# A change to a kernel

A Trainium2 kernel in raw Bass. Each change is traced through the code before it is run; then its result is given, and at the end why.

## The inputs

From the reference program:

~~~python
D_MODEL = 1024
BATCH = 1
SEQ = 1024
DEPTH = 1
ATT_HEADS = 8
HEAD_DIM = 64
D_ATT = ATT_HEADS * HEAD_DIM
Q_BLOCK = 128
ATT_SCALE = HEAD_DIM ** -0.5
FORGET_BIAS_MEAN = 2.0
D_CONV = 256
CONV_WIDTH = 31
POOL_WINDOWS = (2, 4, 8, 16)
N_POOL = len(POOL_WINDOWS)
POOL_GROUP = 64
D_POOL = N_POOL * POOL_GROUP
D_MIX = D_ATT + D_CONV + D_POOL
D_IN = 3 * D_ATT + ATT_HEADS + 2 * D_CONV + D_POOL
D_FF = 2816
FFN_CONV_WIDTH = 3
EPS = 1e-6
NEG = -1e30
DA_HEADS = 4
DA_QK = DA_HEADS * 2 * HEAD_DIM
DA_V = DA_HEADS * 2 * HEAD_DIM
NA_HEADS = 8
NA_W = NA_HEADS * HEAD_DIM
GRID_W = 64
NA_ROWS = 8
NA_COLS = 16
D_FF_2 = int(math.ceil(8 * D_MODEL / 3 / 256) * 256)
IN_COLS = 2 * DA_QK + DA_V + 3 * NA_W + 2 * D_MODEL
NEG_2 = -1e30
_drawn_inputs = setup_inputs
def setup_inputs(seed=0):
    out = dict(first_inputs(seed))
    for name, value in second_inputs(seed + 1).items():
        if name != "x":
            out[name + "_2"] = value
    return out
def setup_inputs(seed=0):
    import zlib
    import numpy as np
    out = dict(_drawn_inputs(seed))
    spreads = {}
    factors = {'norm1_g': 2.802,
     'q_norm_g': 8.0,
     'k_norm_g': 8.0,
     'conv_ln_g': 12.213,
     'conv_ln_b': 11.513,
     'norm2_g': 3.092,
     'lambda_q1_2': 8.0,
     'subln_w_2': 23.155,
     'rpb_2': 25.915,
     'post_mix_w_2': 19.899,
     'pre_ffn_w_2': 13.922,
     'post_ffn_w_2': 27.422,
     'conv_dw_b': 4.28}
    for name, (base, spread) in spreads.items():
        noise = np.random.default_rng([zlib.crc32(name.encode()), seed]).standard_normal(out[name].shape)
        drawn = base * np.exp(spread * noise) if base else spread * noise
        out[name] = __import__('jax').numpy.asarray(drawn.astype(out[name].dtype))
    for name, factor in factors.items():
        out[name] = (out[name] * factor).astype(out[name].dtype)
    return out
~~~

## The kernel

This version passes the check below. Parts that the changes do not touch are left out, as marked.

~~~python
from collections import namedtuple
from contextlib import ExitStack
import numpy as np
import concourse.bass as bass
from concourse import mybir
F32 = mybir.dt.float32
F32R = mybir.dt.float32r
ALU = mybir.AluOpType
ACT = mybir.ActivationFunctionType
P = 128
NTOK = 1024
NT = 8
# ... lines 13 to 18 left out
TOP = 229344
# ... lines 20 to 31 left out
def f32(ap):
    return ap.bitcast(F32)
# ... lines 34 to 44 left out
def weight_tiles():
# ... lines 46 to 61 left out
    t += [("wb", n, 512) for n in range(NT)]
# ... lines 63 to 72 left out
TILE = {(name, key): s for s, (name, key, _) in enumerate(TILES)}
# ... lines 74 to 90 left out
def low_engines():
    count = {"d": 0, "p": 0}
    g0, wb0 = TILE["w2in", ("g", 0)], TILE["wb", 0]
    for s in range(len(TILES)):
        on = "p" if 1 <= s <= TILE["wout", 0] or g0 < s <= wb0 else "d"
# ... lines 96 to 98 left out
SEMAPHORES = """
    aev apo bev bh bl bqs brc brn brv brw bsph bspl bsq bst bvt cc cuc cum dcst dcum dev dg0 dg1 dinv dld0 dld1
    dld2 dld3 dnck0 dnck1 dpl0 dpl1 dqs0 dqs1 dsp0 dsp1 dsp2 dsp3 dstk0 dstk1 dstk2 dsum dtab0 dtab1 dum dx2
    dya0 dya1 dyw0 dyw1 ex fad fga fgz fmu foD foP fsc fy g2a g2s gem gh gl gtc gtm gts hlh hll hp idr kone lae
    lam lnc2 lnm lnq lnrc lnrow lnsq lnst lnt lny mhl mtr mx mxh mxl nm nrb nrc nrow nsq nst pa ph pl po ps pt
    pta ptd pv pwh pwl pwo qmr qn qrc qrow qsq qsqrt qst raw0 raw1 sc sig step tad tap tex tpv tr tsc tyc ucn
    ucv uev uh ul umul usl vone vt wba wbe wbh wbl wev wh wlD wlP wsm wya x3a x3h x3l x3m xacc xh xl xs ya yn
# ... lines 106 to 111 left out
    def then_inc(self, sem, n=1):
        self.ins.then_inc(sem, n)
        self.queue.counted(sem, n)
class Queue:
    def __init__(self, e):
        self.e, self.met, self.count, self.own = e, {}, {}, None
    def wait_ge(self, sem, n):
        if n > 0 and self.met.get(id(sem), 0) < n:
            self.met[id(sem)] = n
            self.e.wait_ge(sem, n)
# ... lines 122 to 127 left out
    def act(self, out, in_, func, **kw):
        return Issued(self, self.e.activation(out, in_, func, **kw))
    def tt(self, out, a, b, op):
        return Issued(self, self.e.tensor_tensor(out, a, b, op))
# ... lines 132 to 169 left out
class Program:
    def __init__(self, nc, io, ctx):
        self.nc, self.io, self.S = nc, io, Sems(*[ctx.enter_context(nc.semaphore("s_" + n)) for n in SEMAPHORES])
# ... lines 173 to 185 left out
        self.Ah = [self.AH[:, k, :] for k in range(NT)]
        self.Al = [self.AL[:, k, :] for k in range(NT)]
# ... lines 188 to 254 left out
        self.GH = [self.UH1[:, k, :] for k in range(NU)] + self.Ah[6:8]
        self.GL = [self.UL1[:, k, :] for k in range(NU)] + self.Al[6:8]
# ... lines 257 to 277 left out
        last = Area(nc, tab_lo, TOP)
        mid = Area(nc, va_lo, pt_hi)
        self.tabS = [last.get("tabS", [P, 1664]), mid.get("tabS", [P, 1664])]
        self.mcN = last.get("mc", [P, 128], F32R)
# ... lines 282 to 295 left out
        self.MH = w.get("MH", [P, NT, NTOK], F32R)
        self.ML = w.get("ML", [P, NT, NTOK], F32R)
        mark = w.at
        w.at = lo + 76 * 1024
        self.ga = [w.get("ga", [P, NTOK]) for _ in range(8)]
# ... lines 301 to 332 left out
    def w_low(self, q, s):
        w = TILES[s][2]
        q.wait_ge(self.S.wh, s + 1)
        q.tt(self.wl[:, s % 2, 0:w], self.raw[:, s % 2, 0:w], f32(self.wh[:, s % 2, 0:w]), ALU.subtract).then_inc(
# ... lines 337 to 340 left out
    def half_product(self, q, s, hi, lo, nk, half, b, m=P, ready=None, ks=None, first=True, last=True):
        h, l = self.w_ready(q, s)
        out, c = self.bank(b)[0:m, :], HALF[half]
        ks = list(range(nk)) if ks is None else ks
        for k in ks:
            if ready:
                ready(k)
            ws = slice(k * m, k * m + m)
            q.mm(out, h[:, ws], hi[k][:, c], first and k == ks[0], False)
            q.mm(out, h[:, ws], lo[k][:, c], False, False)
            t = q.mm(out, l[:, ws], hi[k][:, c], False, last and k == ks[-1])
        if last:
            t.then_inc(self.S.gem)
            assert q.count[id(self.S.gem)] == GEM[s, half if (s, half) in GEM else 0]
    def product(self, q, s, hi, lo, nk, pr, m=P, ready=None, ks=None):
        for half in range(2):
            self.half_product(q, s, hi, lo, nk, half, 2 * pr + half, m, ready, ks)
# ... lines 358 to 452 left out
    def pe_a(self, q):
        S = self.S
        q.wait_ge(S.dcst, 32)
        def win(name, m=P):
            self.a_free(q, name)
            self.product(q, self.a_tile(name), self.Ah, self.Al, 8, self.a_pair(name), m, lambda k: q.wait_ge(S.xl, k + 1))
# ... lines 459 to 512 left out
        for kc in range(4):
            self.value_part(q, 0, kc, (self.Ah, self.Al), 0, free0, TILE["wv", (0, kc)])
        for kc in range(4):
# ... lines 516 to 540 left out
            self.value_part(q, 1, kc, (self.Ah, self.Al), 4, free1, TILE["wv", (1, kc)],
# ... lines 542 to 544 left out
        for n in range(2):
# ... lines 546 to 550 left out
            self.product(q, TILE["pw", n], [x[0][:, :] for x in self.HL1], [x[1][:, :] for x in self.HL1], 2, n)
    def act_a(self, q):
        S = self.S
# ... lines 554 to 556 left out
        for k in range(NT):
            x = self.xin[k % 3][:, :]
            q.wait_ge(self.dld(k % 3), 16 * (k // 3 + 1))
            q.act(self.Ah[k], x, ACT.Copy, scale=self.V("g1", k)).then_inc(S.xh)
# ... lines 561 to 670 left out
        for n in range(2):
            q.wait_ge(S.gem, GEM_END[wv + 7])
            q.act(self.Ah[6 + n], self.pout[n][:, :], ACT.Copy).then_inc(S.mxh)
        for n in range(2):
# ... lines 675 to 679 left out
            q.act(self.Ah[4 + n], self.cacc[n][:, :], ACT.Copy).then_inc(S.mxh)
    def dve_a(self, q):
        S = self.S
        q.wait_ge(S.dcst, 32)
        for k in range(NT):
            x = self.xin[k % 3][:, :]
            q.wait_ge(S.xh, k + 1)
            q.stt(self.Al[k], x, self.V("g1", k), f32(self.Ah[k]), ALU.mult, ALU.subtract).then_inc(S.xl)
# ... lines 688 to 694 left out
        q.tt(self.pwl[:, :], self.pwr[:, :], f32(self.pwh[:, :]), ALU.subtract).then_inc(S.pwl)
# ... lines 696 to 731 left out
        def pool_tile(i):
# ... lines 733 to 744 left out
            for b, p0, p1 in ((v, 0, 64), (u, 64, 128)):
# ... lines 746 to 749 left out
                q.stt(self.T1[i][p0:p1, :], b[p0:p1, 16:], self.cst[p0:p1, C_IW + i:C_IW + i + 1],
                      self.T1[2][p0:p1, :], ALU.mult, ALU.subtract).then_inc(S.pt)
        def low(b, n, src):
            q.wait_ge(S.hlh, n)
            q.tt(self.HL1[b][1][:, :], src, f32(self.HL1[b][0][:, :]), ALU.subtract).then_inc(S.hll)
        def first(n):
# ... lines 756 to 777 left out
        first(0)
# ... lines 779 to 789 left out
        first(1)
        second(0)
        taps(self.TAPS["k0"], 31)
        first(2)
# ... lines 794 to 797 left out
        first(3)
        taps(self.TAPS["k1"], 62)
        for n in range(4, 8):
            first(n)
# ... lines 802 to 823 left out
        for n in range(4):
# ... lines 825 to 827 left out
            q.tt(self.Al[t], src[:, :], f32(self.Ah[t]), ALU.subtract).then_inc(S.mxl)
# ... lines 829 to 831 left out
        S = self.S
# ... lines 833 to 844 left out
        after = {7: [0], 8: [1], 9: [2], 12: [3], 13: [4], 14: [5], 15: [6, 7]}
# ... lines 846 to 857 left out
        S = self.S
# ... lines 859 to 887 left out
        S = self.S
# ... lines 889 to 905 left out
        S = self.S
# ... lines 907 to 911 left out
        S = self.S
# ... lines 913 to 919 left out
    def max_halves(self, q, h):
        S = self.S
# ... lines 922 to 927 left out
        q.tt(self.mc[:, 96:104], m, f32(self.mc[:, 64:72]), ALU.subtract).then_inc(S.mhl)
    def max_rows(self, q, h):
        S = self.S
# ... lines 931 to 937 left out
    def pe_att1(self, q):
        S = self.S
        def step(n):
            h, kb = n // 8, self.KB1[n % 8]
            qt, kh, kl, qm = self.stk1[h % 3]
            ks = slice(kb * 128, kb * 128 + 128)
# ... lines 944 to 947 left out
            for c in range(kb // 4, 2):
                at = slice(max(kb * 128, c * 512), c * 512 + 512)
                out = self.pair(n % 2)[:, at]
                q.mm(out, kh[:, ks], qt[:, at], True, False)
                i = q.mm(out, kl[:, ks], qm[:, at], False, c > kb // 4)
                if c == kb // 4:
                    i = q.mm(self.pair(n % 2)[:, ks], self.maskR[:, :], self.idR[:, :], False, True)
# ... lines 955 to 977 left out
    def act_att1(self, q):
        S = self.S
# ... lines 980 to 986 left out
        def taken(h):
            q.wait_ge(S.tpv, 8 * h + 8)
            q.wait_ge(S.mxl, 2)
# ... lines 990 to 993 left out
        def high(tl):
            q.wait_ge(S.yn, 2 * tl + 2)
            q.act(self.Ah[tl], self.YT1[:, :], ACT.Copy).then_inc(S.mxh)
# ... lines 997 to 1006 left out
    def dve_att1(self, q):
        S = self.S
# ... lines 1009 to 1013 left out
        def share(h):
            a = 64 * (h % 2)
            q.wait_ge(S.dinv, 32 * h + 32)
            q.wait_ge(S.tyc, h + 1)
            q.wait_ge(S.mxl, 4 + h // 2)
            q.tt(self.YT1[a:a + 64, :], self.YS[h % 2][a:a + 64, :], self.RBc[a:a + 64, :], ALU.mult).then_inc(S.yn)
        def mixed(tl):
            q.wait_ge(S.mxh, 5 + tl)
            q.tt(self.Al[tl], self.YT1[:, :], f32(self.Ah[tl]), ALU.subtract).then_inc(S.mxl)
        for n in range(64):
            h, s = n // 8, n % 8
            for u in self.units_at(n):
                self.maxes(q, u)
            if s == 2 and h >= 2:
                share(h - 2)
            if n >= 28 and n % 16 == 12:
                mixed((n - 28) // 16)
            if s == 5:
                if h < 7:
                    self.max_halves(q, h + 1)
                if h:
                    inverse(h - 1)
            if s == 6 and h < 7:
                self.max_rows(q, h + 1)
        self.w_low(q, TILE["wout", 1])
        share(6)
        inverse(7)
        share(7)
        mixed(3)
    def pool_att1(self, q):
        S = self.S
        q.wait_ge(S.gem, GEM_END[TILE["pw", 1]])
        q.memset(f32(self.stk1[2][2][:, :]), 1.0).then_inc(S.kone)
        for h in range(8):
            a = 64 * (h % 2)
            row = 64 - h % 2
            q.wait_ge(S.tyc, h + 1)
            q.dma(self.io["s_sum"][h:h + 1, :], self.YS[h % 2][row:row + 1, :]).then_inc(S.dsum, 16)
            q.wait_ge(S.dsum, 32 * h + 16)
            q.wait_ge(S.yrc, h)
            q.wait_ge(S.mxl, 4)
            q.dma(self.scol8[:, 0:8], self.io["s_sum"][h:h + 1, :].rearrange("o (p c) -> (o p) c", c=8)).then_inc(S.dsum, 16)
            q.wait_ge(S.yrc, h + 1)
            q.wait_ge(S.dinv, 32 * h)
            q.dma(self.io["s_inv"][h:h + 1, :].rearrange("o (p c) -> (o p) c", c=8), self.scol8[:, 8:16]).then_inc(S.dinv, 16)
            q.wait_ge(S.dinv, 32 * h + 16)
            q.wait_ge(S.yn, h - 1)
            q.dma(self.RBc[a:a + 64, :], self.io["s_inv"][h:h + 1, :].to_broadcast([64, NTOK])).then_inc(S.dinv, 16)
    def att1_head(self, q, h):
        S = self.S
        q.wait_ge(S.dcum, 16)
        q.wait_ge(S.mx, 8 * (h - 1))
        q.dma(self.nck[h % 2][:, :], self.io["s_cum"][h:h + 1, :].to_broadcast([P, NTOK])).then_inc(
            (S.dnck0, S.dnck1)[h % 2], 16)
        q.wait_ge(S.dpl0, 32 * (h // 2 + 1))
        q.wait_ge(S.dpl1, 32 * (h // 2 + 1))
        q.wait_ge(S.kone, min(h, 2) + 1)
        if h == 2:
            q.wait_ge(S.mxl, 4)
        q.wait_ge(S.tsc, 8 * (h - 2))
        q.wait_ge(S.sc, 8 * (h - 2))
        qt, kh, kl, qm = self.stk1[h % 3]
        sem = (S.dstk0, S.dstk1, S.dstk2)[h % 3]
        t, r = h // 2, 64 * (h % 2)
        rr = slice(r, r + 64)
        q.dma(qt[0:64, :], self.io["s_q"][t, 0, rr, :]).then_inc(sem, 16)
        q.dma(qt[64:128, :], self.io["s_q"][t, 1, rr, :]).then_inc(sem, 16)
        q.dma(kh[0:64, :], self.io["s_k"][t, 0, rr, :]).then_inc(sem, 16)
        q.dma(kh[64:128, :], self.io["s_k"][t, 0, rr, :]).then_inc(sem, 16)
        q.dma(kl[0:64, :], self.io["s_k"][t, 1, rr, :]).then_inc(sem, 16)
        q.dma(qm[0:64, :], self.io["s_q"][t, 0, rr, :]).then_inc(sem, 16)
    def sp_att1(self, q):
        for h in range(2, 8):
            self.att1_head(q, h)
    def pe_out1(self, q):
        S = self.S
        s = TILE["wout", 0]
        order = [6, 7, 4, 5, 0, 1, 2, 3]
        def ready(k):
            q.wait_ge(S.mxl, order.index(k) + 1)
# ... lines 1094 to 1103 stand in the diff
    def act_out1(self, q):
        S = self.S
        s = TILE["wout", 0]
        def into(n):
            q.act(self.GH[n], self.XR[:, n, :], ACT.Copy, scale=self.V("g2", n)).then_inc(S.gh)
        for n in range(NT):
            if n:
                self.w_high(q, s + n + 1)
            q.wait_ge(S.wev, n + 1)
            if n < 6:
                into(n)
            if n == 0:
                q.act(self.acc2[:, :], self.XR[:, n, :], ACT.Square).then_inc(S.g2s)
            else:
                q.wait_ge(S.g2a, n - 2)
                q.act(self.sq2[n % 2][:, :], self.XR[:, n, :], ACT.Square).then_inc(S.g2s)
        q.wait_ge(S.gem, GEM_END[s + 7])
        into(6)
        into(7)
    def dve_out1(self, q):
        S = self.S
        s = TILE["wout", 0]
        def into(n):
            q.wait_ge(S.gh, n + 1)
            q.stt(self.GL[n], self.XR[:, n, :], self.V("g2", n), f32(self.GH[n]), ALU.mult, ALU.subtract).then_inc(S.gl)
        for n in range(NT):
            if n:
                self.w_low(q, s + n + 1)
            q.wait_ge(S.gem, GEM[s + n, 1])
            q.wait_ge(self.dld(n % 2), 48 + 16 * (n // 2 + 1))
            q.tt(self.XR[:, n, :], self.pair(n % 2), self.xin2[n % 2][:, :], ALU.add).then_inc(S.wev)
            if n < 6:
                into(n)
            if n == 7:
                q.wait_ge(S.g2s, 8)
                q.wait_ge(S.g2a, 6)
                q.tt(self.acc2[:, :], self.acc2[:, :], self.sq2[1][:, :], ALU.add).then_inc(S.g2a)
        into(6)
        into(7)
    def pool_out1(self, q):
        S = self.S
        for n in range(1, 7):
            q.wait_ge(S.g2s, n + 1)
            q.wait_ge(S.g2a, n - 1)
            q.tt(self.acc2[:, :], self.acc2[:, :], self.sq2[n % 2][:, :], ALU.add).then_inc(S.g2a)
    def sp_out1(self, q):
        S = self.S
        for n in range(NT):
            q.wait_ge(S.mxl, 8)
            q.wait_ge(S.wev, n - 1)
            q.dma(self.xin2[n % 2][:, :], self.io["xT"][n, :, :]).then_inc(self.dld(n % 2), 16)
            self.w_load(q, TILE["wout", 3] + n)
    STEPS1 = [(part, i) for kind, i in ffn_order() for part in
              (("g", "v") if kind == "up" else [("d", n) for n in range(NT)])]
    CHUNK = [c for c, (j0, j1) in enumerate(CH) for _ in range(j0, j1)]
    @staticmethod
    def f_tile(name, step, names):
        part, i = step
        return TILE[names[0], (part, i)] if isinstance(part, str) else TILE[names[1], (i, part[1])]
    def f1_tile(self, step):
        return self.f_tile(None, step, ("up", "down"))
    def f1_evac(self, x):
        ups = sum(isinstance(p, str) for p, _ in self.STEPS1[:x + 1])
        if isinstance(self.STEPS1[x][0], str):
            return self.S.uev, ups
        return self.S.dev, x + 1 - ups
    def u_slot_free(self, q, j, name, first):
        q.wait_ge(self.S.gem, GEM_END[TILE[name, (self.CHUNK[j - 6], 7)]] if j >= 6 else first)
    def pe_ff1(self, q):
        S = self.S
        for x, step in enumerate(self.STEPS1):
            part, i = step
            if x < 2:
                q.wait_ge(S.wev, 7 + x)
            else:
                q.wait_ge(*self.f1_evac(x - 2))
            s = self.f1_tile(step)
            if isinstance(part, str):
                self.product(q, s, self.GH, self.GL, 8, x % 2, P, lambda k: q.wait_ge(S.gl, k + 1))
            else:
                j0, j1 = CH[i]
                self.product(q, s, [self.Ah[j % NU] for j in range(j0, j1)], [self.Al[j % NU] for j in range(j0, j1)],
# ... lines 1186 to 1190 left out
    def act_ff1(self, q):
        S = self.S
        def evac(x):
# ... lines 1194 to 1204 left out
            elif part == "v":
# ... lines 1206 to 1211 left out
                q.act(self.Ah[i % NU], self.cv1[1][:, :], ACT.Copy).then_inc(S.uh)
# ... lines 1213 to 1222 left out
        def into(n):
            a = ORDER2[n]
            q.wait_ge(S.gem, GEM_END[TILE["up", ("v", 21)]] if a > 3 else GEM_END[TILE["down", (4, 7)]])
            q.act(self.Ah[a], self.XR[:, n, :], ACT.Copy, scale=self.V("pre", n)).then_inc(S.ph)
# ... lines 1227 to 1233 left out
    def dve_ff1(self, q):
        S = self.S
# ... lines 1236 to 1250 left out
        def into(n):
            a = ORDER2[n]
            q.wait_ge(S.ph, n + 1)
            q.stt(self.Al[a], self.XR[:, n, :], self.V("pre", n), f32(self.Ah[a]), ALU.mult, ALU.subtract).then_inc(S.pl)
        def evac(x):
# ... lines 1256 to 1260 left out
            elif part == "v":
# ... lines 1262 to 1267 left out
                q.tt(self.Al[i % NU], cv, f32(self.Ah[i % NU]), ALU.subtract).then_inc(S.ul)
# ... lines 1269 to 1288 left out
        S = self.S
# ... lines 1290 to 1303 left out
    def pe_proj2(self, q):
        S = self.S
        Bh, Bl = [self.Ah[a] for a in ORDER2], [self.Al[a] for a in ORDER2]
        for n, key in enumerate(self.PROJ2):
# ... lines 1308 to 1310 left out
            self.product(q, TILE["w2in", key], Bh, Bl, 8, n % 2, P, lambda k: q.wait_ge(S.pl, k + 1))
# ... lines 1312 to 1323 left out
        S = self.S
# ... lines 1325 to 1350 left out
    def dve_proj2(self, q):
        S = self.S
        for n, key in enumerate(self.PROJ2):
# ... lines 1354 to 1364 left out
            q.tt(self.HL2[b][1][:, :], self.T2[b][:, :], f32(self.HL2[b][0][:, :]), ALU.subtract).then_inc(S.bl)
# ... lines 1366 to 1377 left out
        q.tt(self.lt[:, 4:5], self.lt[:, 3:4], self.lt[:, 2:3], ALU.subtract).then_inc(S.lam)
# ... lines 1379 to 1381 left out
        S = self.S
# ... lines 1383 to 1389 left out
        S = self.S
# ... lines 1391 to 1402 left out
    def gate_steps(self, q, u, k0, k1):
        S = self.S
        n, half = u // 2, u % 2
# ... lines 1406 to 1409 left out
        for k in range(k0, k1):
            ws, a = slice(k * P, k * P + P), ORDER2[k]
            q.mm(self.bank(7), h[:, ws], self.Ah[a][:, HALF[half]], k == 0, False)
            q.mm(self.bank(7), h[:, ws], self.Al[a][:, HALF[half]], False, False)
            i = q.mm(self.bank(7), l[:, ws], self.Ah[a][:, HALF[half]], False, k == 7)
# ... lines 1415 to 1418 left out
        S = self.S
# ... lines 1420 to 1454 left out
        S = self.S
# ... lines 1456 to 1496 left out
        S = self.S
# ... lines 1498 to 1535 left out
        S = self.S
# ... lines 1537 to 1553 left out
        S = self.S
# ... lines 1555 to 1610 left out
        S = self.S
# ... lines 1612 to 1623 left out
        S = self.S
        q.wait_ge((S.dstk0, S.dstk1, S.dstk2)[h % 3], (576, 576, 384)[h % 3] + 96 * (h // 3) + (64 if part == 1 else 96))
    def na_km(self, q, h):
        S = self.S
# ... lines 1628 to 1639 left out
        S = self.S
        q.wait_ge((S.dtab0, S.dtab1)[h % 2], (64 if h % 2 == 0 else 0) + 32 * (h // 2) + 16 * part)
    def na_tab(self, q, h):
        S = self.S
# ... lines 1644 to 1649 left out
    def na_tab_keys(self, q, h):
        S = self.S
# ... lines 1652 to 1654 left out
        q.wait_ge(S.tad, 12 * (h - 1))
# ... lines 1656 to 1660 left out
    def pe_na(self, q):
        S = self.S
# ... lines 1663 to 1685 left out
        def step(n):
# ... lines 1687 to 1692 left out
            q.wait_ge(S.tad, n - 2)
            at, ks = slice(c * 512 + cols.start, c * 512 + cols.stop), slice(kb * 128, kb * 128 + 128)
            out = self.bank(n % 3)[:, cols]
            q.mm(out, kh[:, ks], qt[:, at], True, False)
            q.mm(out, kl[:, ks], qm[:, at], False, True).then_inc(S.tsc)
# ... lines 1698 to 1708 left out
        def branch(place):
            for part, a, b in places[place]:
# ... lines 1711 to 1726 left out
                if part == "wa":
# ... lines 1728 to 1732 left out
                    q.wait_ge(S.wsm, a)
                    ws = slice(k * P, k * P + P)
                    q.mm(self.bank(3), h[:, ws], self.Ah[k][:, HALF[half]], k == 0, False)
                    q.mm(self.bank(3), h[:, ws], self.Al[k][:, HALF[half]], False, False)
                    i = q.mm(self.bank(3), l[:, ws], self.Ah[k][:, HALF[half]], False, k == 3)
# ... lines 1738 to 1761 left out
    def act_na(self, q):
        S = self.S
        places = self.branch_places()
        def exps(n):
            x = self.XT[n % 4][:, self.na_step(n)[3]]
            q.wait_ge(S.tad, n + 1)
# ... lines 1768 to 1776 left out
        def high(tl):
            q.wait_ge(S.yn, 8 + 2 * tl + 2)
            q.act(self.Ah[4 + tl], self.RBN[:, :], ACT.Copy).then_inc(S.mxh)
        def branch(place):
            for part, a, b in places[place]:
# ... lines 1782 to 1791 left out
                if part == "split":
                    q.wait_ge(S.brn, 2 * a + 2)
                    q.act(self.Ah[a], yb[:, :], ACT.Copy).then_inc(S.bsph)
# ... lines 1795 to 1809 left out
    def dve_na(self, q):
        S = self.S
# ... lines 1812 to 1821 left out
        def halves(g):
# ... lines 1823 to 1829 left out
            q.tt(self.mcN[:, 96 + c:100 + c], m, f32(self.mcN[:, 64 + c:68 + c]), ALU.subtract).then_inc(S.mhl)
# ... lines 1831 to 1841 left out
        def add(n):
# ... lines 1843 to 1850 left out
            q.tt(self.XT[n % 4][:, cols], self.bank(n % 3)[:, cols], self.tabT[h % 2][:, t0:t0 + cols.stop - cols.start],
                 ALU.add).then_inc(S.tad)
# ... lines 1853 to 1862 left out
        def mixed(tl):
            q.wait_ge(S.mxh, 9 + tl)
            q.tt(self.Al[4 + tl], self.RBN[:, :], f32(self.Ah[4 + tl]), ALU.subtract).then_inc(S.mxl)
        def branch(place):
            for part, a, b in places[place]:
# ... lines 1868 to 1882 left out
                if part == "split":
                    q.wait_ge(S.bsph, a + 1)
                    q.tt(self.Al[a], yb[:, :], f32(self.Ah[a]), ALU.subtract).then_inc(S.bspl)
                if part == "wa" and b == 3:
# ... lines 1887 to 1889 left out
                    q.tt(self.gab[half], self.bank(3), self.gab[half], ALU.mult).then_inc(S.wsm)
# ... lines 1891 to 1900 left out
        for n in range(96):
# ... lines 1902 to 1914 left out
            if n >= 38 and n % 24 == 14:
                mixed((n - 38) // 24)
# ... lines 1917 to 1921 left out
        mixed(3)
    def pool_na(self, q):
        S = self.S
# ... lines 1925 to 1930 left out
            q.wait_ge(S.dsum, 32 * (8 + h) + 16)
            q.dma(self.scolN[:, 0:8], self.io["s_sum"][h:h + 1, :].rearrange("o (p c) -> (o p) c", c=8)).then_inc(S.dsum, 16)
        def inverses(h):
            a = 64 * (h % 2)
            q.wait_ge(S.yrc, 8 + h + 1)
            q.wait_ge(S.dinv, 32 * (8 + h))
            q.dma(self.io["s_inv"][h:h + 1, :].rearrange("o (p c) -> (o p) c", c=8), self.scolN[:, 8:16]).then_inc(S.dinv, 16)
            q.wait_ge(S.dinv, 32 * (8 + h) + 16)
            q.wait_ge(S.mxl, 8 + h // 2)
            q.wait_ge(S.pv, 16)
            q.dma(self.RBN[a:a + 64, :], self.io["s_inv"][h:h + 1, :].to_broadcast([64, NTOK])).then_inc(S.dinv, 16)
        def branch(place):
            for part, a, b in places[place]:
                if part == "wa":
                    n, half, k = a // 2, a % 2, b
                    if half == 0 and k == 2:
                        self.w_low(q, TILE["wa", n] + 1)
                    if k == 3:
                        q.wait_ge(S.wsm, a + 1)
                        q.dma(self.io["s_yaw"][n, :, HALF[half]], self.gab[half]).then_inc((S.dyw0, S.dyw1)[half], 16)
        for n in range(96):
            branch(2 * n)
            if n >= 15 and n % 12 == 3:
                sums((n - 15) // 12)
            if n >= 19 and n % 12 == 7:
                inverses((n - 19) // 12)
            branch(2 * n + 1)
        branch(192)
        sums(7)
        inverses(7)
    def sp_na(self, q):
        S = self.S
        places = self.branch_places()
        def y_load(h):
            q.wait_ge(S.dya0, 32 * (h + 1))
            q.wait_ge(S.dya1, 32 * (h + 1))
            q.wait_ge(S.gtm, 32)
            q.wait_ge(S.pv, 16)
            q.wait_ge(S.bspl, h - 1)
            q.dma(self.yba[h % 2][:, :], self.io["s_ya"][h, :, :]).then_inc((S.dsp0, S.dsp1)[h % 2], 16)
        def g_load(v):
            n, half = v // 2, v % 2
            q.wait_ge((S.dg0, S.dg1)[n % 2], 128)
            q.wait_ge(S.bspl, 4)
            q.wait_ge((S.dyw0, S.dyw1)[half], 16 * n)
            q.dma(self.gab[half], self.io["s_g"][n, :, HALF[half]]).then_inc((S.dsp0, S.dsp1)[half], 16)
        def branch(place):
            for part, a, b in places[place]:
                if part == "split":
                    if a < 2:
                        y_load(a + 2)
                    if a == 3:
                        g_load(0)
                        g_load(1)
                if part == "wa":
                    n, half, k = a // 2, a % 2, b
                    if half == 0 and k == 2:
                        self.w_load(q, TILE["wa", n] + 3)
                    if k == 3 and a + 2 < 16:
                        g_load(a + 2)
        self.na_tab_keys(q, 0)
        self.na_tab(q, 1)
        y_load(0)
        y_load(1)
        for n in range(96):
            h, r = n // 12, n % 12
            if r == 1 and h < 7:
                self.na_km(q, h + 1)
                if h < 6:
                    self.na_qk(q, h + 2)
            if r == 2 and h < 7:
                self.na_tab_keys(q, h + 1)
                if h < 6:
                    self.na_tab(q, h + 2)
            branch(2 * n)
            branch(2 * n + 1)
        branch(192)
    LD = [112, 112, 32, 0, 176, 176, 0, 0]
    def load8(self, i):
        S = self.S
# ... lines 2011 to 2030 stand in the diff
            self.w_low(q, TILE["wb", n] + 1)
            sem, base = self.load8(4 + i)
            q.wait_ge(S.gem, GEM[TILE["wb", n], 1])
            q.wait_ge(sem, base + 16 * (n // 4 + 1))
            q.tt(b, self.pair(n % 2), b, ALU.mult).then_inc(S.wbe)
            if n == 7:
                sem, base = self.load8(i)
                q.wait_ge(sem, base + 32)
# ... lines 2039 to 2046 stand in the diff
            i = n % 4
            sem, base = self.load8(i)
            q.wait_ge(S.wbe, n + 1)
            q.wait_ge(sem, base + 16 * (n // 4 + 1))
            q.tt(self.ga[2 * i][:, :], self.ga[2 * i][:, :], self.ga[2 * i + 1][:, :], ALU.add).then_inc(S.wba)
    def sp_wb(self, q):
        S = self.S
        def load(n):
# ... lines 2055 to 2062 stand in the diff
            q.dma(self.ga[2 * i + 1][:, :], self.io["s_g"][8 + n, :, :]).then_inc(self.load8(4 + i)[0], 16)
        for n in range(3):
            load(n)
        for n in range(NT):
            self.w_load(q, TILE["wb", n] + 3)
            if n + 3 < NT:
                load(n + 3)
    def pe_out2(self, q):
        S = self.S
        mh, ml = [self.MH[:, k, :] for k in range(NT)], [self.ML[:, k, :] for k in range(NT)]
        g0, u0 = TILE["gu", ("g", 0)], TILE["gu", ("u", 0)]
        for half in range(2):
            for n in range(NT):
                x = 8 * half + n
                q.wait_ge(S.wbe, 8)
                q.wait_ge(S.ps, 8 + x - 3)
                self.half_product(q, TILE["w2out", (half, n)], mh, ml, 8, half, (x + 1) % 4, P,
                                  lambda k: q.wait_ge(S.wbl, k + 1))
                if x == 8:
                    q.wait_ge(S.pa, 14)
                    q.wait_ge(S.mx, 192)
                    self.norm_stats(q, 4, self.acc3, 0, 4)
                    self.norm_rows(q, 4, self.rcols[:, 8:12], 0, 4)
        q.wait_ge(S.x3l, 8)
        q.wait_ge(S.ps, 24)
        self.half_product(q, g0, self.Ah, self.Al, 8, 0, 0)
        q.wait_ge(S.pa, 21)
        self.norm_stats(q, 5, self.acc3, 4, 8)
        self.norm_rows(q, 5, self.rcols[:, 12:16], 4, 8)
        self.half_product(q, u0, self.Ah, self.Al, 8, 0, 2)
        self.half_product(q, g0, self.Ah, self.Al, 8, 1, 1, P, lambda k: q.wait_ge(S.x3l, 9 + k))
        self.half_product(q, u0, self.Ah, self.Al, 8, 1, 3)
    def act_out2(self, q):
        S = self.S
        def scales(half):
            self.norm_sqrt(q, 4 + half, 4)
            q.wait_ge(S.nrow, 4 + half)
            q.act(self.RB2[:, HALF[half]], self.bank(4 + half), ACT.Copy).then_inc(S.nrb)
        def x3(n, half):
            c = HALF[half]
            q.wait_ge(S.x3a, 8 * half + n + 1)
            q.act(self.Ah[n][:, c], self.YA[:, n, c], ACT.Copy, scale=self.V("preff", n)).then_inc(S.x3h)
            if n == 0:
                q.wait_ge(S.nst, 4 + half)
                q.act(self.acc3[:, c], self.YA[:, n, c], ACT.Square).then_inc(S.xs)
            else:
                q.wait_ge(S.xacc, 7 + 7 * half + n - 2)
                q.act(self.sq3[n % 2][:, c], self.YA[:, n, c], ACT.Square).then_inc(S.xs)
        for half in range(2):
            c = HALF[half]
            for n in range(NT):
                x = 8 * half + n
                s = TILE["w2out", (half, n)]
                b = self.bank((x + 1) % 4)
                self.w_high(q, s + 1)
                q.wait_ge(S.gem, GEM[s, 0])
                q.wait_ge(S.wbl, 8)
                q.act(self.YA[:, n, c], b, ACT.Copy, scale=self.V("post", n)).then_inc(S.wya)
                if n == 0:
                    q.act(self.acc3[:, c], b, ACT.Square).then_inc(S.ps)
                else:
                    q.wait_ge(S.pa, 7 + 7 * half + n - 2)
                    q.act(self.sq3[n % 2][:, c], b, ACT.Square).then_inc(S.ps)
                if x == 8:
                    scales(0)
                elif half and n <= 4:
                    x3(2 * n - 2, 0)
                    x3(2 * n - 1, 0)
        self.w_high(q, TILE["gu", ("u", 0)])
        scales(1)
        for n in range(NT):
            x3(n, 1)
        self.w_high(q, TILE["gu", ("g", 1)])
    def dve_out2(self, q):
        S = self.S
        def mult(n, half):
            c = HALF[half]
            q.wait_ge(S.nrb, 4 + half)
            q.wait_ge(S.wya, 8 * half + n + 1)
            q.tt(self.YA[:, n, c], self.YA[:, n, c], self.RB2[:, c], ALU.mult).then_inc(S.x3m)
        def x3(n, half):
# ... lines 2144 to 2151 left out
            q.tt(y, y, f32(self.Al[n])[:, c], ALU.add).then_inc(S.x3a)
            q.wait_ge(S.x3h, 8 * half + n + 1)
            q.stt(self.Al[n][:, c], y, self.V("preff", n), f32(self.Ah[n])[:, c], ALU.mult, ALU.subtract).then_inc(S.x3l)
# ... lines 2155 to 2158 left out
        for half in range(2):
# ... lines 2160 to 2178 left out
        S = self.S
# ... lines 2180 to 2184 left out
        for half in range(2):
# ... lines 2186 to 2198 left out
        S = self.S
        return (S.dstk0, S.dstk1, S.dtab0, S.dtab1)[n % 4], (864, 864, 192, 128)[n % 4]
    def sp_out2(self, q):
        S = self.S
# ... lines 2203 to 2206 left out
        q.wait_ge(S.gem, GEM_END[TILE["wb", 7]])
        q.wait_ge(S.dx2, 128)
        for n in range(NT):
            q.dma(self.Al[n], self.io["s_x"][n, :, :]).then_inc(self.load8(n)[0], 16)
        for half in range(2):
# ... lines 2212 to 2226 left out
        S = self.S
# ... lines 2228 to 2237 left out
    def pe_ff2(self, q):
        S = self.S
# ... lines 2240 to 2242 left out
        for x, step in enumerate(self.STEPS2):
# ... lines 2244 to 2248 left out
            if isinstance(part, str):
                self.product(q, s, self.Ah, self.Al, 8, x % 2)
            else:
                j0, j1 = CH[i]
                hi, lo = self.u2(j0, j1)
                self.product(q, s, hi, lo, j1 - j0, x % 2, P, lambda k: q.wait_ge(S.ul, 22 + j0 + k + 1))
        j0, j1 = CH[4]
        hi, lo = self.u2(j0, j1)
        for x, (half, n) in enumerate(self.LAST):
            q.wait_ge(S.uev, 88)
            q.wait_ge(S.fad, x - 3)
            self.half_product(q, TILE["down2", (4, half, n)], hi, lo, j1 - j0, half, (x + 1) % 4, P,
# ... lines 2261 to 2268 left out
    def act_ff2(self, q):
        S = self.S
# ... lines 2271 to 2285 left out
        def last(x):
# ... lines 2287 to 2311 left out
        for x in range(16):
            if x < 15:
                self.w_high(q, TILE["down2", (4,) + self.LAST[x]] + 1)
            if x:
                last(x - 1)
            if x == 8:
                scales(0)
        last(15)
        scales(1)
    def dve_ff2(self, q):
        S = self.S
        def evac(x):
# ... lines 2324 to 2329 left out
            elif part == "u":
# ... lines 2331 to 2338 left out
                q.tt(self.UL2[:, i % NU, :], cv, f32(self.UH2[:, i % NU, :]), ALU.subtract).then_inc(S.ul)
# ... lines 2340 to 2345 left out
        def final(ns, half):
# ... lines 2347 to 2351 left out
            for n in ns:
                if n % 2:
# ... lines 2354 to 2356 left out
                    q.tt(self.YA[:, n, c], self.YA[:, n, c], f32(self.Al[n])[:, c], ALU.add).then_inc(S.foD)
        def last(x):
# ... lines 2359 to 2377 left out
        for x in range(16):
            if x < 15:
                self.w_low(q, TILE["down2", (4,) + self.LAST[x]] + 1)
            if x:
                last(x - 1)
            if x == 8:
                self.norm_recip(q, 7, self.rcols[:, 8:12], 4)
        last(15)
        self.norm_recip(q, 8, self.rcols[:, 12:16], 4)
        final(range(NT), 1)
    def pool_ff2(self, q):
        S = self.S
        def final(ns, half):
            c = HALF[half]
            for n in ns:
                if n % 2 == 0:
# ... lines 2394 to 2396 left out
                    q.tt(self.YA[:, n, c], self.YA[:, n, c], f32(self.Al[n])[:, c], ALU.add).then_inc(S.foP)
        for half, n in self.LAST:
# ... lines 2399 to 2406 left out
    def sp_ff2(self, q):
        S = self.S
# ... lines 2409 to 2415 left out
        for x, s in enumerate(tiles[-16:]):
# ... lines 2417 to 2419 left out
            if half == 0:
# ... lines 2421 to 2423 left out
                q.dma(self.Al[n], self.io["s_x3"][n, :, :]).then_inc(self.load8(n)[0], 16)
# ... lines 2425 to 2435 left out
    def act(self, e):
        q = Queue(e)
        for part in (self.act_a, self.act_att1, self.act_out1, self.act_ff1, self.act_proj2, self.act_att2, self.act_na,
                     self.act_wb, self.act_out2, self.act_ff2):
            part(q)
# ... lines 2441 to 2499 left out
def layout(i):
# ... lines 2501 to 2550 left out
    stages("wb", [(n, cols(i["w_branch_b_2"][0], n)) for n in range(NT)])
# ... lines 2552 to 2609 left out
    for half in range(2):
# ... lines 2611 to 2634 left out
~~~

## The check

Each version is built for the chip and then run in the instruction-level simulator with its race detector on. The run must end, and the outputs must be finite and agree with the reference within bounds. A version can fail by a data race, a semaphore race, a deadlock, NaN or inf, wrong values, a read of memory that it has not written, or a refusal by the build. The simulator fills memory that was never written with NaN and refuses most reads of bytes that still belong to an earlier tile.

## Change 1, to the kernel above

~~~diff
--- before.py
+++ after.py
@@ -1094,10 +1094,10 @@
         for n in range(2):
             q.wait_ge(S.tex, 63 + n)
             for half in range(2):
-                self.half_product(q, s + n, self.Ah, self.Al, 8, half, 2 * n + half, P, ready, order[0:7], True, False)
+                self.half_product(q, s + n, self.Ah, self.Al, 8, half, 2 * n + half, P, ready, order[:(7, 4)[n]], True, False)
         for n in range(2):
             for half in range(2):
-                self.half_product(q, s + n, self.Ah, self.Al, 8, half, 2 * n + half, P, ready, order[7:], False, True)
+                self.half_product(q, s + n, self.Ah, self.Al, 8, half, 2 * n + half, P, ready, order[(7, 4)[n]:], False, True)
         for n in range(2, NT):
             q.wait_ge(S.wev, n - 1)
             self.product(q, s + n, self.Ah, self.Al, 8, n % 2, P, None, order)
@@ -2011,20 +2011,36 @@
         return (S.dld0, S.dld1, S.dld2, S.dld3, S.dsp0, S.dsp1, S.dsp2, S.dsp3)[i], self.LD[i]
     def pe_wb(self, q):
         S = self.S
-        for n in range(NT):
-            if n < 2:
-                q.wait_ge(S.tad, 96)
-                q.wait_ge(S.wsm, 16 * n)
+        s = TILE["wb", 0]
+        def piece(n, half, ks, first, last):
+            self.half_product(q, s + n, self.Ah[4:8], self.Al[4:8], 4, half, 2 * n + half, P,
+                              lambda k: q.wait_ge(S.mxl, 9 + k), ks, first, last)
+        q.wait_ge(S.tad, 96)
+        for n in range(2):
+            q.wait_ge(S.wsm, 16 * n)
+            for half in range(2):
+                piece(n, half, ([0, 1, 2], [0, 1])[n], True, False)
+        for n in range(2):
+            for half in range(2):
+                piece(n, half, ([3], [2, 3])[n], False, True)
+        for n in range(2, NT):
             q.wait_ge(S.wbe, n - 1)
-            self.product(q, TILE["wb", n], self.Ah[4:8], self.Al[4:8], 4, n % 2, P, lambda k: q.wait_ge(S.mxl, 9 + k))
+            self.product(q, s + n, self.Ah[4:8], self.Al[4:8], 4, n % 2)
     def act_wb(self, q):
         S = self.S
+        def mixed(n):
+            q.wait_ge(S.wba, n + 1)
+            q.act(self.MH[:, n, :], self.ga[2 * (n % 4)][:, :], ACT.Copy).then_inc(S.wbh)
         for n in range(NT):
             self.w_high(q, TILE["wb", n] + 1)
-            q.wait_ge(S.wba, n + 1)
-            q.act(self.MH[:, n, :], self.ga[2 * (n % 4)][:, :], ACT.Copy).then_inc(S.wbh)
+            if n:
+                mixed(n - 1)
+        mixed(7)
     def dve_wb(self, q):
         S = self.S
+        def mixed(n):
+            q.wait_ge(S.wbh, n + 1)
+            q.tt(self.ML[:, n, :], self.ga[2 * (n % 4)][:, :], f32(self.MH[:, n, :]), ALU.subtract).then_inc(S.wbl)
         for n in range(NT):
             i = n % 4
             a, b = self.ga[2 * i][:, :], self.ga[2 * i + 1][:, :]
@@ -2039,8 +2055,9 @@
                 q.wait_ge(S.wba, 7)
                 q.wait_own()
                 q.tt(a, a, b, ALU.add).then_inc(S.wba)
-            q.wait_ge(S.wbh, n + 1)
-            q.tt(self.ML[:, n, :], a, f32(self.MH[:, n, :]), ALU.subtract).then_inc(S.wbl)
+            if n:
+                mixed(n - 1)
+        mixed(7)
     def pool_wb(self, q):
         S = self.S
         for n in range(7):
@@ -2055,8 +2072,9 @@
             i = n % 4
             q.wait_ge(S.tpv, 160)
             q.wait_ge(S.mx, 192)
-            q.wait_ge(S.dyw0, 128)
-            q.wait_ge(S.dyw1, 128)
+            q.wait_ge(S.wsm, 16)
+            q.wait_ge(S.dyw0, 16 * (n + 1))
+            q.wait_ge(S.dyw1, 16 * (n + 1))
             q.wait_ge(S.wbl, n - 3)
             q.dma(self.ga[2 * i][:, :], self.io["s_yaw"][n, :, :]).then_inc(self.load8(i)[0], 16)
             q.wait_ge((S.dg0, S.dg1)[n % 2], 128)
~~~

### Trace

**Step 1. The hunks.**
- `pe_out1`: for n=1 the prefix shrinks from 7 entries of `order` to 4 and the suffix grows to 4. Banks 0–3, `mxl`, `gem`, weight tiles wout 0 and 1.
- `pe_wb`: wb 0 and wb 1 are split into an opening and a closing piece each, on banks `2 * n + half`. For n ≥ 2 the product loses its `ready` waits. `tad`, `wsm`, `mxl`, `wbe`, `gem`.
- `act_wb`: the copy into `MH[n]` moves one iteration later, with a trailing `mixed(7)`. `wba`, `wbh`.
- `dve_wb`: the subtraction into `ML[n]` moves likewise. `wbh`, `wbl`.
- `sp_wb`: the waits on 128 for `dyw0`/`dyw1` become `16 * (n + 1)`, and `wsm` 16 is added.

**Step 2. `pe_out1`.** `order` is [6,7,4,5,0,1,2,3]. For n=0 the pieces are seven entries and [3]; for n=1 they are [6,7,4,5] and [0,1,2,3]. Each k appears once per n. `ready(k)` waits `mxl >= order.index(k) + 1`: 1..7 for n=0, 1..4 for n=1 (already met), then 8 for k=3 of n=0, so 5..8 for n=1 are met. No operand is read early. The start flag is `first and k == ks[0]`, given only in the opening pieces; the closing pieces pass `first=False`. The Trainium skill's PSUM page says a `first_mm` clears the bits of its own 2 KiB bank on the quadrants written. Four open groups sit in four banks, so none clears another's bits. `gem` rises only in closing pieces, in the order (0,0), (0,1), (1,0), (1,1), as before. This hunk leaves the sums complete.

**Step 3. `pe_wb` operands and flags.** `self.Ah[4:8]` is indexed by k in 0..3. n=0 takes [0,1,2] then [3]; n=1 takes [0,1] then [2,3]. The callback waits `mxl >= 9 + k`. In `dve_na`, `mixed(tl)` writes `Al[4 + tl]` after waiting `mxh` 9+tl, and is the increment that brings `mxl` to 9+tl. So k=0..2 wait 9..11, and [3] of n=0 waits 12. Are the products n ≥ 2, now without `ready`, protected? They follow the wait for 12 on the same queue, so all eight operands are complete.

**Step 4. `pe_wb` banks.** Scores used `bank(n % 3)`, banks 0–2, read by the additions that raise `tad`; `tad` 96 precedes the first piece. Bank 3 held the wa products, read by the multiply that raises `wsm`; n=1 waits `wsm` 16 before its first matmul on banks 2 and 3. For n=2, `wbe` 1 frees pair 0; for n=7, `wbe` 6 frees pair 1 from n=5. The evacuation waits `GEM[TILE["wb", n], 1]`, met only after both closing pieces. The `gem` order is still (0,0),(0,1),(1,0),(1,1), so the assert in `half_product` sees the same counts. No open bank is read.

**Step 5. Can the interleaving hang?** PE now needs wb 1's high and low parts before wb 0 closes. The low part comes from `dve_wb` n=0, `self.w_low(q, TILE["wb", n] + 1)`, first thing after `mixed(3)` of `dve_na`. The high part is the first act of `act_wb`. `wl` has two slots, so wb 1 displaces wa 7, finished before `wsm` 16, not wb 0. `mixed(3)` depends on heads and normalisation, whose matmuls precede `pe_wb`. The slot waits inside `w_high` and `w_ready` are left out; two consecutive tiles being open is what `pe_out1` already uses in the printed code. wb 2's parts come in iteration 1, after `wbe` 1, which needs wb 0 closed; PE closes it without needing wb 2. No cycle.

**Step 6. The delayed ACT and DVE work.** ACT runs high(1), high(2), mixed(0), high(3), mixed(1), …, high of w2out 0, mixed(6), mixed(7). DVE at n=1 runs low(2), multiply 1, mixed(0).
- DVE mixed(0) waits `wbh` 1; ACT needs `wba` 1; Pool needs `wbe` 1, raised by DVE at n=0. Closed.
- Middle, n=4: DVE low(5) needs high(5), behind ACT mixed(2), which needs `wba` 3, hence `wbe` 3 from DVE n=2. Closed.
- Last: DVE at n=7 waits `wba` 7, adds (`wba` 8), then mixed(6) and mixed(7). ACT mixed(7) waits `wba` 8, already issued. Closed.

SP interleaves: `load(n)` waits `wbl` n−3. `load(4)` waits `wbl` 1, raised by DVE at n=1; DVE at n=1 needs loads 0 and 1 only. `load(7)` waits `wbl` 4, raised at n=4, which needs `load(4)`. `w_load` of wb j+3 sits behind `load(j+2)`, waiting `wbl` j−1, raised at n=j−1. Progress holds.

**Step 7. Reuse of `ga`.** `load(4)` overwrites `ga[0]` and `ga[1]`. `wbl` 1 means mixed(0) has finished reading `ga[0]`; that follows `wbh` 1 and `wba` 1, so ACT's and Pool's reads are done too. `mixed` uses `2 * (n % 4)`, the same index as the former `a`. For n=7 the DVE's own addition reaches mixed(7) through `wba` 8, ACT, `wbh` 8, a real completion path.

**Step 8. The relaxed store waits.** `load(n)` reads `s_yaw[n]`, both halves. Pool stores unit a = 2n+half with +16 on the half's semaphore, so store n brings it to 16(n+1). Could a later store's partial increments meet that value? The DMA page of the Trainium skill warns of exactly this for two transfers in flight on one semaphore. Here `g_load(v)` waits `dyw >= 16 * n` before refilling `gab[half]`; the multiply that raises `wsm` follows, then the store. So store n+1 of a half is issued only after store n finished. The value is unambiguous.

**Step 9. What else did 128 order?** `load8(4 + i)` uses `dsp0..dsp3`, and `dsp0`/`dsp1` also count the `g_load`s. An early `ga` load there could mix with the last `g_load`. `wsm` 16 means all sixteen multiplies consumed their gates, so those counts are settled at base 176. The added wait restores that.

Do `ga`, `MH` or `ML` share bytes with `gab`? Store 7 of each half may still read `gab` while `load(0)` writes, since `wsm` 16 does not cover the store's read. `ga` starts at `lo + 76 * 1024`, 12 KiB past the end of `ML`; `gab`'s place is left out. `g_load` waits `bspl` 4, which suggests that it shares with `yba`, not with `ga`. The printed lines do not settle it and show no overlap.

**Step 10. After the stage.** `pe_out2` waits `wbe` 8 and `wbl` k+1; ACT's first copy into `YA` waits `wbl` 8. These increments still number eight. Multiply 7 needs `load(7)`, which waits 128 on both store semaphores, so everything behind `wbe` 8 follows every store.

**Step 11. Weighing.** No printed line shows a fault. The riskiest new access is `load(0)` writing `ga` while the last stores are in flight: its DRAM read is closed by `16 * (n + 1)` with the serialised stores, its semaphore by `wsm` 16. The only remaining exposure is an unseen overlap with `gab`, which would be a data race. The forecast is a pass.

Verdict before the run: it passes the check (chance of passing: 82 in 100).

### Result

The version passed the check. It also gave the right result on a Trainium2 chip.

## Why change 1 passed

A near version failed with a semaphore race:

~~~text
SemaphoreRace: SP (I-921) increments semaphore 134:s_dsp0 from 176 to 192 and is not ordered after DVE (I-6470)'s wait for it >= 176, which can be met by SP (I-913) (incremented it to 176) and also by this update: on hardware the wait may pass after either.
~~~

From that version to this one:

~~~diff
--- before.py
+++ after.py
@@ -2073,4 +2073,5 @@
             q.wait_ge(S.tpv, 160)
             q.wait_ge(S.mx, 192)
+            q.wait_ge(S.wsm, 16)
             q.wait_ge(S.dyw0, 16 * (n + 1))
             q.wait_ge(S.dyw1, 16 * (n + 1))
~~~

The riskiest place is the relaxed wait in `sp_wb`. SP has already waited `16 * n` = 112 on `dyw0` and `dyw1` to issue its last two `g_load`s. So `16 * (n + 1)` adds nothing until `load(7)`.

`load8(4)` is `dsp0` with base 176, and half 0's gate loads use `dsp0` too: two `y_load`s and eight `g_load`s add 160 to an earlier 16. The load of `ga[1]` in `load(0)` then raises it to 192.

Without `q.wait_ge(S.wsm, 16)`, nothing orders that increment after the DVE's wait for 176, or after the increments which that wait counted. The message says so: SP I-921 (176 to 192) against DVE I-6470, which SP I-913 should meet. I-913 is likely `g_load(14)`, I-921 likely that `ga[1]` load. The DVE wait likely belongs to the unit-14 multiply, whose wait line is not printed.

`wsm` 16 comes after that multiply, so the wait has passed. The earlier 128 on `dyw0` gave the same order, because the last store waits `wsm` a + 1.

The rule comes from the message. The DMA page of the Trainium skill supports it for the chip: increments of two transfers in flight on one semaphore can fill a count early. The near version on a chip: not run.

The trace in hindsight. The forecast was right. Step 9 decided it: it asked what else 128 ordered, found `dsp0`/`dsp1` shared between gate loads and `ga` loads, and closed that with `wsm` 16 at base 176. The near version's message confirms this. Step 5 is wrong in one detail: it puts both of wb 2's parts after `wbe` 1, but in the printed lines only the low part, on DVE, follows it; `act_wb` now issues high(2) before `mixed(0)`, as step 6 itself lists. Its conclusion stands, since PE closes wb 0 without either part. Step 8 holds; recounted, its wait is already met for n up to 6, since SP waited 112 earlier. Steps 5 and 9 rested partly on left-out lines: the slot waits in `w_ready` and `w_high`, and the places of `gab` and of `MH`'s start. The result settles the first doubt for this run and shows no race between `ga` and `gab` in the checker; the chip run gave the right result.

To carry over. When a wait on a store's completion is relaxed, list what the larger count also ordered, and check that each DMA semaphore reused by the next stage is incremented only after the earlier stage's waits on it have passed, or after the increments that those waits count.
